# A change to a kernel

A Trainium2 kernel in Tile. Each change is traced through the code before it is run; then its result is given, and at the end why.

## The inputs

From the reference program:

~~~python
D_MODEL = 1024
BATCH = 1
SEQ = 256
DEPTH = 1
CHUNK = 64
CONV_CH = D_MODEL
CONV_K = 31
D_INNER = 2 * D_MODEL
HEAD_DIM = 64
N_HEADS = D_INNER // HEAD_DIM
N_GROUPS = 8
HEADS_PER_GROUP = N_HEADS // N_GROUPS
D_STATE = 128
SSM_CONV_K = 4
XBC_CH = D_INNER + 2 * N_GROUPS * D_STATE
FFN_HIDDEN = ((8 * D_MODEL // 3 + 255) // 256) * 256
RMS_EPS = 1e-6
LN_EPS = 1e-5
OFF_Z = 2 * CONV_CH
OFF_XBC = OFF_Z + D_INNER
OFF_DT = OFF_XBC + XBC_CH
OFF_GATE = OFF_DT + N_HEADS
IN_COLS = OFF_GATE + 2 * D_MODEL
LRU_HEADS = 16
LRU_HEAD_DIM = 64
D_LRU = LRU_HEADS * LRU_HEAD_DIM
SC_GROUPS = 8
SC_GROUP_DIM = 64
D_SC = SC_GROUPS * SC_GROUP_DIM
D_MIX = D_LRU + D_SC
D_IN = 2 * D_LRU + 3 * D_SC
LRU_CONV_WIDTH = 4
SC_CONV_WIDTH = 3
RG_C = 8.0
D_FF = 3 * D_MODEL
FFN_CONV_WIDTH = 3
EPS = 1e-6
_drawn_inputs = setup_inputs
def setup_inputs(seed=0):
    out = dict(first_inputs(seed))
    for name, value in second_inputs(seed + 1).items():
        if name != "x":
            out[name + "_2"] = value
    return out
def setup_inputs(seed=0):
    import zlib
    import numpy as np
    out = dict(_drawn_inputs(seed))
    spreads = {}
    factors = {'gate_b': 8.0,
     'glu_b': 4.783,
     'conv_ln_b': 5.726,
     'conv_pw_b': 3.452,
     'ssm_conv_b': 2.689,
     'norm1_g_2': 5.926,
     'lru_conv_b_2': 27.568,
     'lru_ba_2': 64.0,
     'lru_bx_2': 64.0,
     'norm2_g_2': 46.376,
     'final_g_2': 7.493}
    for name, (base, spread) in spreads.items():
        noise = np.random.default_rng([zlib.crc32(name.encode()), seed]).standard_normal(out[name].shape)
        drawn = base * np.exp(spread * noise) if base else spread * noise
        out[name] = jnp.asarray(drawn.astype(out[name].dtype))
    for name, factor in factors.items():
        out[name] = (out[name] * factor).astype(out[name].dtype)
    return out
~~~

## The kernel

This version passes the check below.

~~~python
from collections import deque
from contextlib import ExitStack, contextmanager
from functools import partial
import concourse.bass as bass
import concourse.tile as tile
from concourse import mybir
from concourse._compat import with_exitstack
F32 = mybir.dt.float32
F32R = mybir.dt.float32r
BF16 = mybir.dt.bfloat16
AF = mybir.ActivationFunctionType
ALU = mybir.AluOpType
PSUM = bass.MemoryType.PSUM
P = 128
T = 256
DM = 1024
FH = 2816
DFF = 3072
RMS_EPS = 1e-6
LN_EPS = 1e-5
OFF_Z, OFF_XBC, OFF_DT, OFF_GATE = 2048, 4096, 8192, 8224
AHEAD = 1
WARM = 8
DTLATE = 15.0
WHOLE = (0, 14, 38, 40)
ROUNDS = 1
VERBOSE = 0
MIX = 1.0
PIECE = 4
THIN = (56, 57, 58, 90, 91, 92, 110, 111, 112)
REST = 3.0
FINE = 1
UBUFS = 30
NPROD = (4, 4, 4, 4)
LATER = 200.0
RATE = 1.5
DELAY = 2
XLATE = 0.0
SOON = 20.0
TOL = 100.0
TABLE_US = 8.0
COLS = [
    ("mix_pre_g", 8), ("glu_b", 16), ("conv_dw_w", 31 * 8), ("conv_dw_b", 8),
    ("conv_ln_g", 8), ("conv_ln_b", 8), ("conv_pw_b", 8), ("ssm_conv_w", 4 * 32),
    ("ssm_conv_b", 32), ("gate_b", 16), ("d_skip", 16), ("ssm_norm_g", 16),
    ("dt_bias", 1), ("a_log", 1),
    ("lru_conv_w_2", 4 * 8), ("lru_conv_b_2", 8), ("lru_ba_2", 8), ("lru_bx_2", 8),
    ("lru_lambda_2", 8), ("sc_conv_w_2", 3 * 4), ("ffn_conv_w_2", 3 * 48),
]
COFF, _n = {}, 0
for _name, _w in COLS:
    COFF[_name] = _n
    _n += _w
NCOL = _n
K8 = [(0, 4), (4, 4)]
K12 = [(8, 4), (0, 4), (4, 4)]
K22 = [(0, 2)] + [(k, 4) for k in range(2, 22, 4)]
K24 = [(k, 4) for k in range(0, 24, 4)]
K_ID, K_LOW, K_MASK, K_E, K_SEL, K_N = 0, 128, 256, 384, 416, 432
def free_size(ap):
    n = 1
    for d in ap.shape[1:]:
        n *= d
    return n
def cost_ns(eng, method, args, kw):
    out = args[0]
    n = free_size(out)
    if eng == "pe":
        if method == "transpose":
            return 0.8333 * n
        lhs = args[1]
        if lhs.dtype == BF16:
            return 0.4167 * n
        if lhs.dtype == F32R:
            return (0.4167 if n >= 256 else 1.6667) * n
        return (1.6667 if free_size(lhs) > 64 else 0.9) * n
    if eng == "act":
        t = (51 if args[1].space == PSUM else 93) + 0.8333 * n
        t += 93 * sum(isinstance(kw.get(k), bass.AP) for k in ("bias", "scale"))
        return t + (92 if "accum_out" in kw else 0)
    if eng == "dve":
        if method == "scalar_tensor_tensor":
            return (129 if isinstance(args[2], bass.AP) else 67) + 1.042 * n
        if method == "tensor_scalar":
            return (129 if isinstance(args[2], bass.AP) else 67) + 0.52 * n
        if method in ("tensor_copy", "memset"):
            return 67 + 0.52 * n
        return 67 + (6.3 if method == "reciprocal" else 1.042) * n
    return 100 + 0.9 * n
class Op:
    __slots__ = ("i", "eng", "ns", "calls", "prio", "deps", "tiles", "func", "dma")
class Recorder:
    LATENCY = 130.0
    TABLES = {AF.Exp: 1, AF.Sigmoid: 2, AF.Silu: 3, AF.Gelu_apprx_tanh: 4, AF.Sqrt: 5}
    def __init__(self, nc):
        self.nc, self.ops, self.clock, self.offset, self.group = nc, [], 0.0, 0.0, None
        self.seen, self.open = {}, False
        self.tensors = {}
    def engine(self, key, eng):
        return Engine(self, key, eng)
    @contextmanager
    def shift(self, us):
        old, self.offset = self.offset, self.offset + us
        yield
        self.offset = old
    @contextmanager
    def block(self):
        self.open, self.group = True, None
        yield
        self.open, self.group = False, None
    def region(self, ap):
        t = ap.tensor
        row = 1
        for d in t.shape[1:]:
            row *= d
        if ap.space == PSUM:
            return (0, 128, 0, row)
        p, f = divmod(ap.offset, row)
        last = f + sum((n - 1) * s for s, n in ap.ap[1:])
        return (p, p + ap.ap[0][1], f, last + 1)
    def add(self, key, eng, method, args, kw):
        outs = [args[0]] + ([kw["accum_out"]] if "accum_out" in kw else [])
        ins = [x for x in (*args[1:], *(v for k, v in kw.items() if k != "accum_out")) if isinstance(x, bass.AP)]
        dma = method == "dma_start"
        ns = 60.0 if dma else cost_ns(key, method, args, kw)
        if self.open and self.group is not None:
            op = self.group
            op.ns += ns
        else:
            op = Op()
            op.i, op.eng, op.ns, op.calls, op.deps, op.tiles = len(self.ops), key, ns, [], set(), set()
            op.prio = self.clock + self.offset
            op.func = args[2] if key == "act" and not dma else None
            op.dma = 0
            self.ops.append(op)
            self.group = op
        if dma:
            op.dma = 4 * free_size(args[0]) * args[0].shape[0]
        op.calls.append((eng, method, args, kw))
        if key == "pe":
            self.clock += ns / 1000
        for aps, w in ((ins, False), (outs, True)):
            for ap in aps:
                t = ap.tensor
                if not hasattr(t, "tag_meta"):
                    continue
                self.tensors[t.name] = t
                op.tiles.add(t.name)
                r = self.region(ap)
                kept = []
                for o, q, ow in self.seen.setdefault(t.name, []):
                    hit = q[0] < r[1] and r[0] < q[1] and q[2] < r[3] and r[2] < q[3]
                    if hit and (w or ow) and o != op.i:
                        op.deps.add(o)
                    inside = r[0] <= q[0] and q[1] <= r[1] and r[2] <= q[2] and q[3] <= r[3]
                    if not (w and inside):
                        kept.append((o, q, ow))
                if (op.i, r, w) not in kept:
                    kept.append((op.i, r, w))
                self.seen[t.name] = kept
    def links(self):
        ops = self.ops
        self.succ = [[] for _ in ops]
        for o in ops:
            for d in o.deps:
                self.succ[d].append(o.i)
        self.uses, self.order, self.where = {}, {}, {}
        for o in ops:
            for t in sorted(o.tiles):
                if t not in self.uses:
                    self.where[t] = self.tensors[t].tag
                    self.order.setdefault(self.where[t], []).append(t)
                self.uses[t] = self.uses.get(t, 0) + 1
    def place(self, prio):
        ops, succ, where = self.ops, self.succ, self.where
        n = len(ops)
        users, order = dict(self.uses), {k: list(v) for k, v in self.order.items()}
        slots = {}
        for t, tag in where.items():
            slots.setdefault(tag, [(0.0, k, ()) for k in range(self.tensors[t].tag_meta.bufs)])
        wait = [len(o.deps) for o in ops]
        ready, end, start = [0.0] * n, [0.0] * n, [0.0] * n
        self.after = [[] for _ in ops]
        placed, mine_of, touched, number = set(), {}, {}, 1000
        free, able = {}, {}
        for o in ops:
            able.setdefault(o.eng, set())
            free[o.eng] = 0.0
            if not wait[o.i]:
                able[o.eng].add(o.i)
        table, dma_free = 0, 0.0
        out = []
        def slot_time(new):
            s = 0.0
            for tag in {where[t] for t in new}:
                mine = [t for t in new if where[t] == tag]
                earlier = min(order[tag].index(t) for t in mine)
                if len(slots[tag]) < earlier + len(mine):
                    return None
                s = max(s, sorted(slots[tag])[len(mine) - 1][0])
            return s
        while len(out) < n:
            best = None
            for e, ids in able.items():
                cand = []
                low = None
                for i in ids:
                    s = max(free[e], ready[i])
                    if best is not None and s > best[0] + TOL:
                        continue
                    if low is not None and s > low + TOL:
                        continue
                    new = [t for t in ops[i].tiles if t not in placed]
                    if new:
                        q = slot_time(new)
                        if q is None:
                            continue
                        s = max(s, q)
                    if low is None or s < low:
                        low = s
                    cand.append((s, i))
                pick = None
                for s, i in cand:
                    if s <= low + TOL:
                        p = prio[i]
                        if e == "act" and self.TABLES.get(ops[i].func, table) != table:
                            p += TABLE_US
                        if pick is None or (p, i) < pick[:2]:
                            pick = (p, i, s)
                if pick and (best is None or pick[2] < best[0]):
                    best = (pick[2], pick[1], e)
            if best is None:
                raise RuntimeError("no instruction can be placed")
            s, i, e = best
            o = ops[i]
            ns = o.ns
            if e == "act":
                f = self.TABLES.get(o.func)
                if f is not None and f != table:
                    table, ns = f, ns + 1283
                elif o.func == AF.Tanh and table in (0, 5):
                    table, ns = 1, ns + 1283
            start[i], free[e] = s, s + ns
            end[i] = s + ns
            if o.dma:
                dma_free = max(dma_free, s + 1500) + o.dma / 360
                end[i] = dma_free + 500
            able[e].discard(i)
            for t in o.tiles - placed:
                placed.add(t)
                tag = where[t]
                k = min(slots[tag])
                slots[tag].remove(k)
                order[tag].remove(t)
                for j in k[2]:
                    self.after[j].append(i)
            for t in o.tiles:
                users[t] -= 1
                touched.setdefault(t, []).append(i)
                if not users[t]:
                    number += 1
                    slots[where[t]].append((max(end[j] for j in touched[t]) + 50, number, tuple(touched[t])))
            for j in succ[i]:
                lat = 0.0 if ops[j].eng == e == "pe" else self.LATENCY
                ready[j] = max(ready[j], end[i] + lat)
                wait[j] -= 1
                if not wait[j]:
                    able[ops[j].eng].add(j)
            out.append(o)
        self.span, self.start, self.end_of = max(end), start, end
        return out
    def latest(self):
        ops, late, cursor = self.ops, {}, {}
        for o in sorted(ops, key=lambda o: (-self.end_of[o.i], -o.i)):
            t = cursor.get(o.eng, self.span)
            for j in self.succ[o.i]:
                t = min(t, late[j] - (0.0 if ops[j].eng == o.eng == "pe" else self.LATENCY))
            for j in self.after[o.i]:
                if j in late:
                    t = min(t, late[j] - 50)
            hold = self.end_of[o.i] - self.start[o.i]
            late[o.i] = t - hold
            cursor[o.eng] = t - (60.0 if o.dma else hold)
        return [late[o.i] / 1000 for o in ops]
    def schedule(self):
        self.links()
        prio = [o.prio for o in self.ops]
        best, out = None, None
        for k in range(ROUNDS):
            got = self.place(prio)
            if VERBOSE: print(k, self.span)
            if best is None or self.span < best:
                best, out, keep = self.span, got, (self.start, self.end_of)
            late = self.latest()
            prio = [MIX * l + (1 - MIX) * p for l, p in zip(late, prio)]
        self.span, (self.start, self.end_of) = best, keep
        return out
    def issue(self, call):
        eng, method, args, kw = call
        return getattr(eng, method)(*args, **kw)
    def run(self, tc):
        with tc.manual_schedule():
            for o in self.schedule():
                for call in o.calls:
                    self.issue(call)
class Engine:
    def __init__(self, rec, key, eng):
        self.rec, self.key, self.eng = rec, key, eng
    def __getattr__(self, method):
        return partial(self.put, method)
    def put(self, method, *args, **kw):
        self.rec.add(self.key, self.eng, method, args, kw)
@with_exitstack
def block_kernel(ctx: ExitStack, tc: tile.TileContext, a: dict, out: bass.AP):
    nc = tc.nc
    rec = Recorder(nc)
    act, dve, pe = rec.engine("act", nc.scalar), rec.engine("dve", nc.vector), rec.engine("pe", nc.tensor)
    sync, pool = rec.engine("sp", nc.sync), rec.engine("pool", nc.gpsimd)
    cp = ctx.enter_context(tc.tile_pool(name="cp", bufs=1))
    wp = ctx.enter_context(tc.tile_pool(name="wp", bufs=3))
    hp = ctx.enter_context(tc.tile_pool(name="hp", bufs=4))
    bp = ctx.enter_context(tc.tile_pool(name="bp", bufs=7))
    tp = ctx.enter_context(tc.tile_pool(name="tp", bufs=9))
    sp = ctx.enter_context(tc.tile_pool(name="sp", bufs=16))
    cvp = ctx.enter_context(tc.tile_pool(name="cvp", bufs=4))
    prp = ctx.enter_context(tc.tile_pool(name="prp", bufs=2))
    up = ctx.enter_context(tc.tile_pool(name="up", bufs=UBUFS))
    pa = ctx.enter_context(tc.tile_pool(name="pa", bufs=4, space=PSUM))
    pm = ctx.enter_context(tc.tile_pool(name="pm", bufs=4, space=PSUM))
    cnt = [0]
    def nm(s):
        cnt[0] += 1
        return f"{s}{cnt[0]}"
    def u(dt=F32, shape=(P, 2, T)):
        return up.tile(list(shape), dt, tag="u", name=nm("u"))
    def big(dt=F32, shape=(P, DM)):
        return bp.tile(list(shape), dt, tag="b", name=nm("b"))
    def row(dt=F32, shape=(64, T)):
        return tp.tile(list(shape), dt, tag="t", name=nm("t"))
    def small(n):
        return sp.tile([P, n], F32, tag="s", name=nm("s"))
    def acc():
        return pa.tile([P, 2, T], F32, tag="acc", name=nm("acc"))
    def misc(shape=(P, 2, T), dt=F32):
        return pm.tile(list(shape), dt, tag="m", name=nm("m"))
    def flat(t):
        return t.rearrange("p a b -> p (a b)")
    units = []
    def cols_unit(w, k0, nk, c0):
        units.append((nk, [(slice(0, 512), w[k0 * P:(k0 + nk) * P, c0:c0 + 512])]))
    def pair_unit(w, k0, nk, c0, c1):
        units.append((nk, [
            (slice(0, 256), w[k0 * P:(k0 + nk) * P, c0:c0 + 256]),
            (slice(256, 512), w[k0 * P:(k0 + nk) * P, c1:c1 + 256]),
        ]))
    w_in, w_in_2 = a["w_in"], a["w_in_2"]
    for g in range(4):
        for k in (0, 4):
            pair_unit(w_in, k, 4, 256 * g, 1024 + 256 * g)
    def w_in_group(c):
        for k in (0, 4):
            cols_unit(w_in, k, 4, c)
    for g in range(4):
        w_in_group(OFF_XBC + 2048 + 512 * g)
    for g in range(4):
        w_in_group(OFF_Z + 512 * g)
        w_in_group(OFF_XBC + 512 * g)
    for g in range(4):
        w_in_group(OFF_GATE + 512 * g)
    for g in range(2):
        for k in (0, 4, 8, 12):
            cols_unit(a["ssm_out_w"], k, 4, 512 * g)
    for g in range(2):
        for k in (0, 4):
            cols_unit(a["conv_pw_w"], k, 4, 512 * g)
    for k in (0, 4):
        for c in range(2):
            cols_unit(a["w_out"], k, 4, 512 * c)
    for g in range(11):
        for k in (0, 4):
            pair_unit(a["w_gate_up"], k, 4, 256 * g, FH + 256 * g)
    for k, n in K22:
        for c in range(2):
            cols_unit(a["w_down"], k, n, 512 * c)
    for c in (1024, 0, 512, 2560, 3072, 2048, 1536):
        for k in (0, 4):
            cols_unit(w_in_2, k, 4, c)
    for k, n in K12:
        for c in range(2):
            cols_unit(a["w_out_2"], k, n, 512 * c)
    for g in range(12):
        for k in (0, 4):
            pair_unit(a["w_up_2"], k, 4, 256 * g, DFF + 256 * g)
    for k, n in K24:
        for c in range(2):
            cols_unit(a["w_down_2"], k, n, 512 * c)
    wt = {}
    fine = set(THIN)
    issued, taken = [0], [0]
    def ahead(n):
        while issued[0] < min(n, len(units)):
            i = issued[0]
            nk, parts = units[i]
            raw = wp.tile([P, 4, 512], F32, tag="raw", name=f"raw{i}")
            if i in WHOLE:
                n = 2 if i == 0 else nk
                for k in range(0, nk, n):
                    for cs, src in parts:
                        sync.dma_start(raw[:, k:k + n, cs], src[k * P:(k + n) * P].rearrange("(k p) c -> p k c", p=P))
                wt[i] = (raw, None, nk)
                issued[0] += 1
                continue
            hi = wp.tile([P, 4, 512], F32R, tag="hi", name=f"hi{i}")
            lo = wp.tile([P, 4, 512], F32R, tag="lo", name=f"lo{i}")
            for cs, src in parts:
                sync.dma_start(raw[:, :nk, cs], src.rearrange("(k p) c -> p k c", p=P))
            n = PIECE if issued[0] not in fine else FINE
            for k in range(0, nk, n):
                ks = slice(k, min(k + n, nk))
                act.activation(hi[:, ks], raw[:, ks], AF.Copy)
                dve.tensor_tensor(lo[:, ks], raw[:, ks], hi[:, ks].bitcast(F32), ALU.subtract)
            wt[i] = (hi, lo, nk)
            issued[0] += 1
    def take():
        i = taken[0]
        taken[0] += 1
        ahead(i + 1 + AHEAD)
        return wt.pop(i)
    def fit(o, x):
        return o.rearrange("p (t n) -> p t n", t=2) if len(x.shape) == 3 else o
    def half(x, t):
        return x[:, t] if len(x.shape) == 3 else x[:, t * P:(t + 1) * P]
    steps, credit = deque(), [0.0]
    def hook():
        credit[0] += RATE
        while steps and credit[0] >= 1.0:
            steps.popleft()()
            credit[0] -= 1.0
        credit[0] = min(credit[0], RATE)
    def mm3(ps, lh, ll, rh, rl, start, stop):
        pe.matmul(ps, lh, rh, start=start, stop=False, skip_group_check=True)
        pe.matmul(ps, ll, rh, start=False, stop=False, skip_group_check=True)
        pe.matmul(ps, lh, rl, start=False, stop=stop, skip_group_check=True)
    def a_group(h, nu, hw=None):
        ps = (acc(), acc())
        for i in range(nu):
            hi, lo, nk = take()
            last = i == nu - 1
            if lo is None:
                for k in range(nk):
                    for b in range(2):
                        with rec.block():
                            for c in (2 * b, 2 * b + 1):
                                pe.matmul(ps[b][:, c % 2], hi[:, k, c * P:(c + 1) * P], hw[4 * i + k],
                                          start=i == 0 and k == 0 and c % 2 == 0, stop=last and k == nk - 1, skip_group_check=True)
                    hook()
                continue
            for c in range(4):
                cs = slice(c * P, (c + 1) * P)
                o = fit(ps[c // 2][:, c % 2], h[0][0])
                with rec.block():
                    for k in range(nk):
                        hh, hl = h[4 * i + k]
                        s0 = i == 0 and k == 0 and c % 2 == 0
                        pe.matmul(o, hi[:, k, cs], hh, start=s0, stop=False, skip_group_check=True)
                        pe.matmul(o, hi[:, k, cs], hl, start=False, stop=False, skip_group_check=True)
                with rec.block():
                    for k in range(nk):
                        pe.matmul(o, lo[:, k, cs], h[4 * i + k][0], start=False, stop=last and k == nk - 1, skip_group_check=True)
                hook()
        return ps
    def b_part(o, w, h, k0, t, first, last):
        hi, lo, nk = w
        with rec.block():
            for k in range(nk):
                hh, hl = h[k0 + k]
                pe.matmul(o, half(hh, t), hi[:, k], start=first and k == 0, stop=False, skip_group_check=True)
                pe.matmul(o, half(hl, t), hi[:, k], start=False, stop=False, skip_group_check=True)
        with rec.block():
            for k in range(nk):
                pe.matmul(o, half(h[k0 + k][0], t), lo[:, k], start=False, stop=last and k == nk - 1, skip_group_check=True)
    def b_pair(h):
        w = [take(), take()]
        ps = [flat(acc()) for _ in range(2)]
        for t in range(2):
            for i in range(2):
                b_part(ps[t], w[i], h, 4 * i, t, i == 0, i == 1)
        return ps
    def b_all(h, k_units, done):
        ps = [[flat(acc()) for _ in range(2)] for _ in range(2)]
        for i, (k0, _) in enumerate(k_units[:-1]):
            for c in range(2):
                w = take()
                for t in range(2):
                    b_part(ps[t][c], w, h, k0, t, i == 0, False)
        w = [take(), take()]
        warm = small(1)
        act.activation(warm, w[0][0][:, 0, 0:1].bitcast(F32), AF.Sqrt, scale=0.0)
        for t in range(2):
            for c in range(2):
                b_part(ps[t][c], w[c], h, k_units[-1][0], t, False, True)
            done(t, ps[t])
    def split(src):
        hi, lo = u(F32R), u(F32R)
        act.activation(hi, src, AF.Copy)
        dve.tensor_tensor(lo, src, hi.bitcast(F32), ALU.subtract)
        return [(hi[:, i], lo[:, i]) for i in range(2)]
    def new_h():
        hi, lo = [[hp.tile([P, 2, 4, P], F32R, tag="h", name=nm("h")) for _ in range(2)] for _ in range(2)]
        return hi, lo, [(hi[k // 4][:, :, k % 4], lo[k // 4][:, :, k % 4]) for k in range(8)]
    xt = [big(), big()]
    kc = cp.tile([P, K_N], F32, name="kc")
    pc = cp.tile([P, NCOL], F32, name="pc")
    sync.dma_start(kc[:, :P], a["consts"][:, :P])
    act.dma_start(xt[0], a["x"][:P, :])
    sync.dma_start(xt[1], a["x"][P:, :])
    act.dma_start(pc[:, :8], a["cols"][:, :8])
    ahead(1)
    sync.dma_start(kc[:, P:], a["consts"][:, P:])
    sync.dma_start(pc[:, 8:], a["cols"][:, 8:])
    def col(name, i, rows=P):
        return pc[:rows, COFF[name] + i:COFF[name] + i + 1]
    ident = kc[:, K_ID:K_ID + P]
    low = kc[:, K_LOW:K_LOW + P]
    ones = cp.tile([P, P], F32, name="ones")
    dve.memset(ones, 1.0)
    eps = cp.tile([P, 3], F32, name="eps")
    dve.memset(eps[:, 0:1], RMS_EPS)
    dve.memset(eps[:, 1:2], LN_EPS)
    dve.memset(eps[:, 2:3], 4.0 * RMS_EPS)
    idb = cp.tile([P, P], BF16, name="idb")
    mkb = cp.tile([P, 2, P], BF16, name="mkb")
    er = cp.tile([64, 32], F32R, name="er")
    def rstd_of(ss, n, scale, e=0):
        sd, rs = small(n), small(n)
        act.activation(sd, ss, AF.Sqrt, bias=eps[:, e:e + 1], scale=scale)
        dve.reciprocal(rs, sd)
        return rs
    def sum_sq(dst, src):
        junk = u(F32, (P, 512))
        act.activation(junk, src, AF.Square, accum_out=dst)
    def norm_col(parts, e=0):
        ss, s1 = small(2), small(1)
        for c in range(2):
            sum_sq(ss[:, c:c + 1], parts[c])
        dve.tensor_tensor(s1, ss[:, 0:1], ss[:, 1:2], ALU.add)
        return rstd_of(s1, 1, 1.0 / DM, e)
    def diag(rs):
        d = row(F32, (P, P))
        dve.tensor_scalar(d, ident, rs, None, ALU.mult)
        return d
    def put_t(src, hi, lo, c, t, dg=None):
        ps = misc((P, 4, P))
        for k in range(4):
            x = src[:, k * P:(k + 1) * P]
            if dg is None:
                pe.transpose(ps[:, k], x, ident)
            else:
                pe.matmul(ps[:, k], x, dg, start=True, stop=True, skip_group_check=True)
        act.activation(hi[c][:, t], ps, AF.Copy)
        dve.tensor_tensor(lo[c][:, t], ps, hi[c][:, t].bitcast(F32), ALU.subtract)
    def softplus(dst, v, mk):
        e, rc, z, z2, q, mx = mk(), mk(), mk(), mk(), mk(), mk()
        act.activation(e, v, AF.Abs)
        act.activation(e, e, AF.Exp, scale=-1.0)
        dve.tensor_scalar(rc, e, 2.0, None, ALU.add)
        dve.reciprocal(rc, rc)
        dve.tensor_tensor(z, e, rc, ALU.mult)
        dve.tensor_tensor(z2, z, z, ALU.mult)
        dve.tensor_scalar(q, z2, 1.0 / 15.0, None, ALU.mult)
        for c in (13.0, 11.0, 9.0, 7.0, 5.0, 3.0):
            dve.scalar_tensor_tensor(q, q, 1.0 / c, z2, ALU.add, ALU.mult)
        dve.scalar_tensor_tensor(q, q, 1.0, z, ALU.add, ALU.mult)
        dve.tensor_scalar(mx, v, 0.0, None, ALU.max)
        dve.scalar_tensor_tensor(dst, q, 2.0, mx, ALU.mult, ALU.add)
    def load_row(name):
        r = big()
        sync.dma_start(r, a[name].to_broadcast([P, DM]))
        return r
    act.activation(small(1), eps[:, 0:1], AF.Sqrt)
    ps = acc()
    for _ in range(WARM):
        pe.matmul(ps[:, 0, :P], ones, ones, start=True, stop=True)
    hw = [big(F32, (P, 4, T)) for _ in range(2)]
    hh, hl = [[hp.tile([P, 4, T], F32R, tag="h", name=nm("h")) for _ in range(2)] for _ in range(2)]
    xp = [misc() for _ in range(4)]
    ss, s1 = small(3), small(1)
    act.activation(big(), xt[0], AF.Square, accum_out=ss[:, 0:1])
    sum_sq(ss[:, 1:2], xt[1][:, :512])
    dve.scalar_tensor_tensor(u(F32, (P, 512)), xt[1][:, 512:], 1.0, xt[1][:, 512:], ALU.mult, ALU.mult, accum_out=ss[:, 2:3])
    for t in range(2):
        for k in range(8):
            pe.transpose(xp[k // 2][:, k % 2, t * P:(t + 1) * P], xt[t][:, k * P:(k + 1) * P], ident)
    rs = [rstd_of(ss[:, 0:1], 1, 1.0 / DM)]
    dve.tensor_tensor(s1, ss[:, 1:2], ss[:, 2:3], ALU.add)
    rs.append(rstd_of(s1, 1, 1.0 / DM))
    rb = acc()
    for t in range(2):
        pe.matmul(rb[:, 0, t * P:(t + 1) * P], rs[t].to_broadcast([P, P]), ident, start=True, stop=True, skip_group_check=True)
    for i in range(4):
        xg = u()
        for c in range(2):
            g = col("mix_pre_g", 2 * i + c)
            if c:
                dve.tensor_scalar(xg[:, c], xp[i][:, c], g, None, ALU.mult)
            else:
                act.activation(xg[:, c], xp[i][:, c], AF.Copy, scale=g)
        j, ks = i // 2, slice(2 * i % 4, 2 * i % 4 + 2)
        dve.tensor_tensor(hw[j][:, ks], xg, rb[:, 0].unsqueeze(1).to_broadcast([P, 2, T]), ALU.mult)
        act.activation(hh[j][:, ks], hw[j][:, ks], AF.Copy)
        dve.tensor_tensor(hl[j][:, ks], hw[j][:, ks], hh[j][:, ks].bitcast(F32), ALU.subtract)
    h = [(hh[k // 4][:, k % 4], hl[k // 4][:, k % 4]) for k in range(8)]
    hw = [hw[k // 4][:, k % 4] for k in range(8)]
    with rec.shift(DTLATE):
        dve.tensor_copy(idb, ident)
        for r in range(2):
            dve.tensor_copy(mkb[:, r], kc[:, K_MASK:K_MASK + P])
        act.activation(er, kc[:64, K_E:K_E + 32], AF.Copy)
        wd, wdh, wdl = big(F32, (P, 8, P)), big(F32R, (P, 8, P)), big(F32R, (P, 8, P))
        pool.memset(wd, 0.0)
        for r in range(2):
            sync.dma_start(wd[:, :, 32 * r:32 * r + 32], w_in[:, OFF_DT:OFF_DT + 32].rearrange("(k p) c -> p k c", p=P))
        act.activation(wdh, wd, AF.Copy)
        dve.tensor_tensor(wdl, wd, wdh.bitcast(F32), ALU.subtract)
        ps = misc()
        for k in range(8):
            mm3(fit(ps[:, 0], h[k][0]), wdh[:, k], wdl[:, k], h[k][0], h[k][1], k == 0, k == 7)
        dv, dt, adt, acs = row(), row(), row(), row()
        act.activation(dv, ps[:64, 0], AF.Identity, bias=col("dt_bias", 0, 64))
        softplus(dt, dv, row)
        an = small(1)
        act.activation(an[:64], col("a_log", 0, 64), AF.Exp)
        dve.tensor_scalar(adt, dt, an[:64], -1.0, ALU.mult, ALU.mult)
        for c in range(2):
            cs = slice(c * P, (c + 1) * P)
            dve.tensor_tensor_scan(acs[:, cs], ones[:64], adt[:, cs], 0.0, ALU.mult, ALU.add)
        ah = row(F32R)
        act.activation(ah, acs, AF.Copy)
        st = cp.tile([64, 3, P], F32R, name="st")
        for seg, c in ((0, 1), (1, 0), (2, 1)):
            cs = slice(c * P, (c + 1) * P)
            dve.tensor_copy(st[:32, seg], ah[:32, cs].bitcast(F32))
            dve.tensor_tensor(st[32:64, seg], acs[32:64, cs], ah[32:64, cs].bitcast(F32), ALU.subtract)
        ps = misc((P, 6, 32))
        for i, (src, c) in enumerate(((dt, 0), (dt, 1), (acs, 1), (acs, 0), (adt, 0))):
            pe.transpose(ps[:, i], src[:32, c * P:(c + 1) * P], ident[:32, :32])
        tok = cp.tile([P, 5, 32], F32, name="tok")
        dve.tensor_copy(tok, ps[:, :5])
        bias = cp.tile([P, 3, 32], F32, name="bias")
        dve.tensor_scalar(bias[:, 0:2], tok[:, 2:4], -1.0, None, ALU.mult)
        ps = misc((P, 1, 32))
        pe.matmul(ps[:, 0], low, tok[:, 4], start=True, stop=True)
        dve.tensor_copy(bias[:, 2], ps[:, 0])
    cv, v = [], []
    def tap(k, ct):
        y, x = cv[ct // 2][:, ct % 2], v[ct // 2][:, ct % 2]
        w = col("conv_dw_w", 31 * ct + k)
        if k == 30:
            act.activation(y, x, AF.Identity, scale=w, bias=col("conv_dw_b", ct))
        else:
            s = 30 - k
            dve.scalar_tensor_tensor(y[:, s:], x[:, :T - s], w, y[:, s:], ALU.mult, ALU.add)
    def tap2(k, i):
        s = 30 - k
        pr = prp.tile([P, 2, T], F32, tag="pr", name=nm("pr"))
        for c in range(2):
            act.activation(pr[:, c, s:], v[i][:, c, :T - s], AF.Copy, scale=col("conv_dw_w", 31 * (2 * i + c) + k))
        dve.tensor_tensor(cv[i][:, :, s:], cv[i][:, :, s:], pr[:, :, s:], ALU.add)
    def conv_taps(i):
        cv.append(cvp.tile([P, 2, T], F32, tag="cv", name=nm("cv")))
        for k in range(30, -1, -1):
            if k < 30 and (k * NPROD[i]) // 30 != ((k + 1) * NPROD[i]) // 30:
                tap2(k, i)
            else:
                tap(k, 2 * i)
                tap(k, 2 * i + 1)
    for g in range(4):
        pv, pg = a_group(h, 2, hw)
        sg, vt = u(), u()
        for c in range(2):
            act.activation(sg[:, c], pg[:, c], AF.Sigmoid, bias=col("glu_b", 8 + 2 * g + c))
        for c in range(2):
            dve.scalar_tensor_tensor(vt[:, c], pv[:, c], col("glu_b", 2 * g + c), sg[:, c], ALU.add, ALU.mult)
        v.append(vt)
        with rec.shift(LATER):
            conv_taps(g)
    xbc = {}
    def xbc_group(g):
        for b, ps in enumerate(a_group(h, 2, hw)):
            y = u()
            for c in range(2):
                ct = 4 * g + 2 * b + c
                w = [col("ssm_conv_w", 4 * ct + k) for k in range(4)]
                act.activation(y[:, c], ps[:, c], AF.Identity, scale=w[3], bias=col("ssm_conv_b", ct))
            for k in (2, 1, 0):
                for c in range(2):
                    s = 3 - k
                    dve.scalar_tensor_tensor(y[:, c, s:], ps[:, c, :T - s], col("ssm_conv_w", 4 * (4 * g + 2 * b + c) + k),
                                             y[:, c, s:], ALU.mult, ALU.add)
            o = u()
            with rec.shift(XLATE):
                act.activation(o, y, AF.Silu)
            xbc[2 * g + b] = o
    live = {}
    def ssd_prep(g):
        xs = xbc[g]
        bt, ct = xbc[8 + g // 2][:, g % 2], xbc[12 + g // 2][:, g % 2]
        pg = misc((P, 512))
        pe.matmul(pg[:, 0:128], bt[:, P:], ct[:, P:], start=True, stop=True, skip_group_check=True)
        pe.matmul(pg[:, 128:384], bt[:, :P], ct, start=True, stop=True, skip_group_check=True)
        gs = u(F32, (P, 512))
        act.activation(gs[:, :384], pg[:, :384], AF.Copy)
        px = misc()
        for c in range(2):
            for s in range(2):
                pe.transpose(px[:, s, c * P:(c + 1) * P], xs[:, c, s * P:(s + 1) * P], ident)
        xd = u()
        for s in range(2):
            for r in range(4):
                hs = slice(64 * r, 64 * r + 64)
                act.activation(xd[:, s, hs], px[:, s, hs], AF.Copy, scale=tok[:, s, 4 * g + r:4 * g + r + 1])
        live[g] = (gs, xd)
    def ssd_a(g, r):
        hd = 4 * g + r
        pd = misc((P, 512))
        pe.matmul(pd[:, :384], er[:, hd:hd + 1].to_broadcast([64, P]), flat(st), start=True, stop=False, skip_group_check=True)
        pe.matmul(pd[:, :256], idb, flat(mkb), start=False, stop=True, skip_group_check=True)
        d = u(F32, (P, 512))
        for i in range(3):
            ss = slice(i * P, (i + 1) * P)
            act.activation(d[:, ss], pd[:, ss], AF.Exp, bias=bias[:, i, hd:hd + 1])
        dve.tensor_tensor(d[:, :384], d[:, :384], live[g][0][:, :384], ALU.mult)
        live[g, r] = d
    def ssd_b(g, r):
        if r == 0:
            live[g, "y"] = misc()
        py, xd, m = live[g, "y"], live[g][1], live.pop((g, r))
        o = py[64 * (r % 2):64 * (r % 2) + 64, r // 2]
        hs = slice(64 * r, 64 * r + 64)
        pe.matmul(o, xd[:, 0, hs], m[:, 128:384], start=True, stop=False, skip_group_check=True)
        pe.matmul(o[:, P:], xd[:, 1, hs], m[:, 0:128], start=False, stop=True, skip_group_check=True)
    def ssd_end(g):
        xs, py = xbc[g], live.pop((g, "y"))
        live.pop(g)
        for c in range(2):
            dve.scalar_tensor_tensor(xs[:, c], xs[:, c], col("d_skip", 2 * g + c), py[:, c], ALU.mult, ALU.add)
        dve.tensor_tensor(xs, xs, zt[g], ALU.mult)
    def ssd_steps(g):
        a, b = [partial(ssd_a, g, r) for r in range(4)], [partial(ssd_b, g, r) for r in range(4)]
        return [partial(ssd_prep, g), a[0], a[1], b[0], a[2], b[1], a[3], b[2], b[3], partial(ssd_end, g)]
    hy = [None] * 16
    def ssd_norm(g0):
        ps = misc()
        for g in range(g0, g0 + 4):
            sq = u()
            act.activation(sq, xbc[g], AF.Square)
            for c in range(2):
                pe.matmul(ps[:4, 0], kc[:, K_SEL + 4 * (g - g0):K_SEL + 4 * (g - g0) + 4], sq[:, c],
                          start=g == g0 and c == 0, stop=g == g0 + 3 and c == 1)
        sd, rs = row(F32, (4, T)), row(F32, (4, T))
        act.activation(sd, ps[:4, 0], AF.Sqrt, bias=eps[:4, 0:1], scale=1.0 / 256)
        dve.reciprocal(rs, sd)
        live["rs", g0] = rs
    def ssd_scale(g):
        pb = misc()
        pe.matmul(pb[:, 0], ident[:4, g % 4:g % 4 + 1].to_broadcast([4, P]), live["rs", g // 4 * 4], start=True, stop=True)
        for c in range(2):
            dve.scalar_tensor_tensor(xbc[g][:, c], xbc[g][:, c], col("ssm_norm_g", 2 * g + c), pb[:, 0], ALU.mult, ALU.mult)
        hy[2 * g:2 * g + 2] = split(xbc[g])
    gt = []
    half_b = small(16)
    dve.tensor_scalar(half_b, pc[:, COFF["gate_b"]:COFF["gate_b"] + 16], 0.5, None, ALU.mult)
    def gate_group(g):
        for b, ps in enumerate(a_group(h, 2, hw)):
            o = u()
            for c in range(2):
                act.activation(o[:, c], ps[:, c], AF.Tanh, scale=0.5, bias=half_b[:, 4 * g + 2 * b + c:4 * g + 2 * b + c + 1])
            if g < 2:
                act.activation(o, o, AF.Identity, bias=ones[:, 0:1])
            gt.append(o)
    zt = []
    def z_group(g):
        for ps in a_group(h, 2, hw):
            z = u()
            act.activation(z, ps, AF.Silu)
            zt.append(z)
    for g in range(4, 8):
        xbc_group(g)
    for g in range(4):
        z_group(g)
        xbc_group(g)
        steps.extend([lambda: None] * DELAY + ssd_steps(2 * g) + ssd_steps(2 * g + 1))
        if g % 2 == 1:
            steps.append(partial(ssd_norm, 2 * g - 2))
            steps.extend(partial(ssd_scale, i) for i in range(2 * g - 2, 2 * g + 2))
    for g in range(4):
        gate_group(g)
    while steps:
        steps.popleft()()
    ps = misc()
    for ct in range(8):
        pe.matmul(ps[:, 0], ones, cv[ct // 2][:, ct % 2], start=ct == 0, stop=ct == 7)
    mu = row(F32, (P, T))
    act.activation(mu, ps[:, 0], AF.Copy, scale=1.0 / DM)
    ps = misc()
    for i in range(4):
        dve.tensor_tensor(cv[i], cv[i], mu.unsqueeze(1).to_broadcast([P, 2, T]), ALU.subtract)
        sq = u()
        act.activation(sq, cv[i], AF.Square)
        for c in range(2):
            pe.matmul(ps[:, 0], ones, sq[:, c], start=i == 0 and c == 0, stop=i == 3 and c == 1)
    sd, rs = row(F32, (P, T)), row(F32, (P, T))
    act.activation(sd, ps[:, 0], AF.Sqrt, bias=eps[:, 1:2], scale=1.0 / DM)
    dve.reciprocal(rs, sd)
    hc = []
    for i in range(4):
        dve.tensor_tensor(cv[i], cv[i], rs.unsqueeze(1).to_broadcast([P, 2, T]), ALU.mult)
        for c in range(2):
            act.activation(cv[i][:, c], cv[i][:, c], AF.Silu, scale=col("conv_ln_g", 2 * i + c), bias=col("conv_ln_b", 2 * i + c))
        hc.extend(split(cv[i]))
    for g in range(2):
        for b, ps in enumerate(a_group(hy, 4, [xbc[k // 2][:, k % 2] for k in range(16)])):
            o = gt[4 + 2 * g + b]
            dve.scalar_tensor_tensor(o, o, 1.0, ps, ALU.add, ALU.mult)
    hm = []
    for g in range(2):
        for b, ps in enumerate(a_group(hc, 2, [cv[k // 2][:, k % 2] for k in range(8)])):
            i = 2 * g + b
            o = gt[i]
            for c in range(2):
                dve.scalar_tensor_tensor(o[:, c], ps[:, c], col("conv_pw_b", 2 * i + c), o[:, c], ALU.add, ALU.mult)
            dve.tensor_tensor(o, o, gt[4 + i], ALU.add)
            hm.extend(split(o))
    def load_rows(*names):
        return [load_row(n) for n in names]
    def mixed_in(post, pre, x, e=0):
        pg, g = load_rows(post, pre)
        xg = [big(), big()]
        for t in range(2):
            dve.tensor_tensor(xg[t], x[t], g, ALU.mult)
        dve.tensor_tensor(g, pg, g, ALU.mult)
        hi, lo, h = new_h()
        rn = [None, None]
        def done(t, ps):
            with rec.shift(-SOON):
                rs = norm_col(ps, e)
                for c in range(2):
                    cs = slice(512 * c, 512 * c + 512)
                    y = u(F32, (P, 512))
                    dve.scalar_tensor_tensor(y, ps[c], rs, g[:, cs], ALU.mult, ALU.mult)
                    dve.tensor_tensor(xg[t][:, cs], xg[t][:, cs], y, ALU.add)
                    put_t(xg[t][:, cs], hi, lo, c, t)
            with rec.shift(REST):
                for c in range(2):
                    cs = slice(512 * c, 512 * c + 512)
                    y = u(F32, (P, 512))
                    dve.scalar_tensor_tensor(y, ps[c], rs, pg[:, cs], ALU.mult, ALU.mult)
                    dve.tensor_tensor(x[t][:, cs], x[t][:, cs], y, ALU.add)
                rn[t] = norm_col([x[t][:, :512], x[t][:, 512:]])
        return done, h, rn
    done, h, rn = mixed_in("mix_post_g", "ffn_pre_g", xt, 2)
    b_all(hm, K8, done)
    f = []
    for g in range(11):
        ps = b_pair(h)
        sg = u()
        for t in range(2):
            act.activation(sg[:, t], ps[t][:, :T], AF.Silu, scale=rn[t])
            dve.scalar_tensor_tensor(sg[:, t], ps[t][:, T:], rn[t], sg[:, t], ALU.mult, ALU.mult)
        pf = misc()
        for c in range(2):
            for t in range(2):
                pe.transpose(pf[:, c, t * P:(t + 1) * P], sg[:, t, c * P:(c + 1) * P], ident)
        f.extend(split(pf))
    c8, lam = small(8), small(8)
    dve.tensor_scalar(lam, pc[:, COFF["lru_lambda_2"]:COFF["lru_lambda_2"] + 8], -1.0, None, ALU.mult)
    softplus(c8, lam, lambda: small(8))
    dve.tensor_scalar(c8, c8, -8.0, None, ALU.mult)
    done, h, rn = mixed_in("ffn_post_g", "norm1_g_2", xt)
    b_all(f, K22, done)
    bd = []
    for w in range(2):
        for i in range(2):
            t_ = u(F32, (P, 4, P))
            sync.dma_start(t_, a["lru_w"][w, 4 * i:4 * i + 4].rearrange("k p c -> p k c"))
            bd.append(t_)
    def gate_half():
        ps = b_pair(h)
        o = [u(F32, (P, 512)) for _ in range(2)]
        for t in range(2):
            act.activation(o[t], ps[t], AF.Gelu_apprx_tanh, scale=rn[t])
        return o
    gg = [gate_half()]
    rb = row(F32, (P, T))
    ps = misc()
    for t in range(2):
        pe.matmul(ps[:, 0, t * P:(t + 1) * P], ones, diag(rn[t]), start=True, stop=True, skip_group_check=True)
    dve.tensor_copy(rb, ps[:, 0])
    rb2 = row(F32, (P, T))
    dve.tensor_tensor(rb2, rb, rb, ALU.mult)
    def both(r):
        return r.unsqueeze(1).to_broadcast([P, 2, T])
    xl = []
    for g in range(2):
        for b, ps in enumerate(a_group(h, 2)):
            z, y = u(), u()
            dve.tensor_tensor(z, ps, both(rb), ALU.mult)
            for c in range(2):
                ct = 4 * g + 2 * b + c
                act.activation(y[:, c], z[:, c], AF.Identity, scale=col("lru_conv_w_2", 4 * ct + 3), bias=col("lru_conv_b_2", ct))
            for k in (2, 1, 0):
                for c in range(2):
                    s = 3 - k
                    dve.scalar_tensor_tensor(y[:, c, s:], z[:, c, :T - s], col("lru_conv_w_2", 4 * (4 * g + 2 * b + c) + k),
                                             y[:, c, s:], ALU.mult, ALU.add)
            xl.append(y)
    la, ea, hx = [None] * 4, [None] * 4, []
    def lru_gates(i):
        pr, pi = misc(), misc()
        for c in range(2):
            ct = 2 * i + c
            pe.matmul(pr[:, c], bd[ct // 4][:, ct % 4], xl[i][:, c], start=True, stop=True, skip_group_check=True)
            pe.matmul(pi[:, c], bd[2 + ct // 4][:, ct % 4], xl[i][:, c], start=True, stop=True, skip_group_check=True)
        r, ig = u(), u()
        for c in range(2):
            act.activation(r[:, c], pr[:, c], AF.Sigmoid, bias=col("lru_ba_2", 2 * i + c))
            act.activation(ig[:, c], pi[:, c], AF.Sigmoid, bias=col("lru_bx_2", 2 * i + c))
        dve.tensor_tensor(xl[i], xl[i], ig, ALU.mult)
        dve.tensor_tensor(r, r, c8[:, 2 * i:2 * i + 2].unsqueeze(2).to_broadcast([P, 2, T]), ALU.mult)
        la[i] = r
    def lru_decay(i):
        e, a2 = u(), u()
        act.activation(e, la[i], AF.Exp)
        act.activation(la[i], la[i], AF.Tanh)
        act.activation(a2, e, AF.Square)
        dve.scalar_tensor_tensor(la[i], a2, 1.0, la[i], ALU.add, ALU.mult)
        ea[i] = e
    def lru_input(i):
        act.activation(la[i], la[i], AF.Sqrt, scale=-1.0)
        dve.tensor_tensor(xl[i], xl[i], la[i], ALU.mult)
        for c in range(2):
            dve.tensor_tensor_scan(la[i][:, c], ea[i][:, c], xl[i][:, c], 0.0, ALU.mult, ALU.add)
    def lru_out(i):
        pg = misc()
        for c in range(2):
            k = (2 * i + c) % 4
            for t in range(2):
                pe.transpose(pg[:, c, t * P:(t + 1) * P], gg[i // 2][t][:, k * P:(k + 1) * P], ident)
        dve.tensor_tensor(la[i], la[i], pg, ALU.mult)
        hx.extend(split(la[i]))
    for i in range(4):
        steps.append(partial(lru_gates, i))
    for i in range(4):
        steps.append(partial(lru_decay, i))
    for i in range(4):
        steps.append(partial(lru_input, i))
    cc = []
    for ps in a_group(h, 2):
        o = u()
        dve.tensor_tensor(o, ps, both(rb2), ALU.mult)
        cc.append(o)
    cy = []
    for b, ps in enumerate(a_group(h, 2)):
        dve.tensor_tensor(cc[b], ps, cc[b], ALU.mult)
        y = u()
        for c in range(2):
            ct = 2 * b + c
            act.activation(y[:, c], cc[b][:, c], AF.Identity, scale=col("sc_conv_w_2", 3 * ct + 2))
            for k in (1, 0):
                s = 2 - k
                dve.scalar_tensor_tensor(y[:, c, s:], cc[b][:, c, :T - s], col("sc_conv_w_2", 3 * ct + k), y[:, c, s:], ALU.mult, ALU.add)
        cy.append(y)
    hs = []
    for b, ps in enumerate(a_group(h, 2)):
        dve.tensor_tensor(cy[b], ps, cy[b], ALU.mult)
        dve.tensor_tensor(cy[b], cy[b], both(rb), ALU.mult)
        hs.extend(split(cy[b]))
    gg.append(gate_half())
    while steps:
        steps.popleft()()
    for i in range(4):
        lru_out(i)
    hx = hx + hs
    hi, lo, h = new_h()
    gr, = load_rows("norm2_g_2")
    def done2(t, ps):
        with rec.shift(-SOON):
            xg = big()
            for c in range(2):
                cs = slice(512 * c, 512 * c + 512)
                dve.tensor_tensor(xt[t][:, cs], ps[c], xt[t][:, cs], ALU.add)
            rs = norm_col([xt[t][:, :512], xt[t][:, 512:]])
            for c in range(2):
                cs = slice(512 * c, 512 * c + 512)
                dve.tensor_tensor(xg[:, cs], xt[t][:, cs], gr[:, cs], ALU.mult)
            d = diag(rs)
            for c in range(2):
                put_t(xg[:, 512 * c:512 * c + 512], hi, lo, c, t, d)
    b_all(hx, K12, done2)
    f = []
    for g in range(12):
        if g == 0:
            ps, pt = b_pair(h), [misc(), misc()]
            for t in range(2):
                y = u(F32, (P, 512))
                act.activation(y, ps[t], AF.Copy)
                for b in range(2):
                    for c in range(2):
                        pe.transpose(pt[b][:, c, t * P:(t + 1) * P], y[:, (2 * b + c) * P:(2 * b + c + 1) * P], ident)
            ps = pt
        else:
            ps = a_group(h, 2)
        ys = []
        for b in range(2):
            y = u()
            for c in range(2):
                act.activation(y[:, c], ps[b][:, c], AF.Identity, scale=col("ffn_conv_w_2", 3 * (24 * b + 2 * g + c) + 2))
            for k in (1, 0):
                for c in range(2):
                    s = 2 - k
                    dve.scalar_tensor_tensor(y[:, c, s:], ps[b][:, c, :T - s], col("ffn_conv_w_2", 3 * (24 * b + 2 * g + c) + k),
                                             y[:, c, s:], ALU.mult, ALU.add)
            ys.append(y)
        act.activation(ys[0], ys[0], AF.Gelu_apprx_tanh)
        dve.tensor_tensor(ys[0], ys[0], ys[1], ALU.mult)
        f.extend(split(ys[0]))
    gr, = load_rows("final_g_2")
    def done3(t, ps):
        y = big()
        with rec.shift(-SOON):
            for c in range(2):
                cs = slice(512 * c, 512 * c + 512)
                dve.tensor_tensor(xt[t][:, cs], ps[c], xt[t][:, cs], ALU.add)
            rs = norm_col([xt[t][:, :512], xt[t][:, 512:]])
            for c in range(2):
                cs = slice(512 * c, 512 * c + 512)
                dve.tensor_tensor(y[:, cs], xt[t][:, cs], gr[:, cs], ALU.mult)
            act.activation(y[:, :512], y[:, :512], AF.Copy, scale=rs)
            act.dma_start(out[t * P:(t + 1) * P, :512], y[:, :512])
            dve.tensor_scalar(y[:, 512:], y[:, 512:], rs, None, ALU.mult)
            sync.dma_start(out[t * P:(t + 1) * P, 512:], y[:, 512:])
    b_all(f, K24, done3)
    rec.run(tc)
_BIG = ["w_in", "conv_pw_w", "ssm_out_w", "w_out", "w_gate_up", "w_down", "w_in_2", "w_out_2", "w_up_2", "w_down_2"]
_ROWS = ["mix_post_g", "ffn_pre_g", "ffn_post_g", "norm1_g_2", "norm2_g_2", "final_g_2"]
_TAPS = {"conv_dw_w": 31, "ssm_conv_w": 4, "lru_conv_w_2": 4, "sc_conv_w_2": 3, "ffn_conv_w_2": 3}
def kernel(**inputs):
    import numpy as _np
    import concourse.bacc as _bacc
    import concourse.tile as _tile
    from concourse import mybir as _mybir
    from concourse.bass_utils import run_bass_kernel_spmd as _run
    ins = {k: _np.asarray(v) for k, v in inputs.items()}
    arrays = {"x": ins["x"].reshape(T, DM)}
    for n in _BIG:
        arrays[n] = ins[n][0]
    for n in _ROWS:
        arrays[n] = ins[n].reshape(1, DM)
    cols = _np.zeros((P, NCOL), _np.float32)
    for n, w in COLS:
        v = ins[n].reshape(ins[n].shape[1:])
        o = COFF[n]
        if n in _TAPS:
            k = _TAPS[n]
            cols[:, o:o + w] = v.reshape(k, w // k, P).transpose(2, 1, 0).reshape(P, w)
        elif n in ("dt_bias", "a_log"):
            cols[:32, o] = v
            cols[32:64, o] = v
        elif n == "d_skip":
            cols[:, o:o + w] = _np.repeat(v, 64).reshape(w, P).T
        else:
            cols[:, o:o + w] = v.reshape(w, P).T
    arrays["cols"] = cols
    lru = _np.zeros((2, 8, P, P), _np.float32)
    for i, n in enumerate(("lru_wa_2", "lru_wx_2")):
        w = ins[n][0]
        for b in range(8):
            lru[i, b, :64, :64] = w[2 * b]
            lru[i, b, 64:, 64:] = w[2 * b + 1]
    arrays["lru_w"] = lru
    i = _np.arange(P)
    k = _np.zeros((P, K_N), _np.float32)
    k[:, K_ID:K_ID + P] = i[:, None] == i[None, :]
    k[:, K_LOW:K_LOW + P] = i[:, None] > i[None, :]
    k[:, K_MASK:K_MASK + P] = _np.where(i[:, None] > i[None, :], -1e30, 0.0)
    k[:, K_E:K_E + 32] = (i[:, None] % 32) == _np.arange(32)[None, :]
    for g in range(4):
        k[:, K_SEL + 5 * g] = 1.0
    arrays["consts"] = k
    nc = _bacc.Bacc("TRN2", target_bir_lowering=False, num_devices=1)
    aps, feed = {}, {}
    for n, v in arrays.items():
        v = _np.ascontiguousarray(v)
        feed[f"in_{n}"] = v
        aps[n] = nc.dram_tensor(f"in_{n}", v.shape, _mybir.dt.from_np(v.dtype), kind="ExternalInput").ap()
    o = nc.dram_tensor("out_0", (T, DM), F32, kind="ExternalOutput").ap()
    with _tile.TileContext(nc) as tc:
        block_kernel(tc, aps, o)
    r = _run(nc, [feed], core_ids=[0])
    return r.results[0]["out_0"].reshape(1, T, DM)
~~~

## The check

Each version is built for the chip and then run in the instruction-level simulator with its race detector on. The run must end, and the outputs must be finite and agree with the reference within bounds. A version can fail by a data race, a semaphore race, a deadlock, NaN or inf, wrong values, a read of memory that it has not written, or a refusal by the build. The simulator fills memory that was never written with NaN and refuses most reads of bytes that still belong to an earlier tile. Tile gives a tile its slot at its first write; tiles of one tag take their slots in the order in which the code first writes them, while other ready work may be reordered; a deadlock over slots is found when the kernel is built.

## Change 1, to the kernel above

~~~diff
--- before.py
+++ after.py
@@ -114,10 +114,25 @@
         for d in t.shape[1:]:
             row *= d
         if ap.space == PSUM:
-            return (0, 128, 0, row)
+            return (0, 128, ((0, row),))
         p, f = divmod(ap.offset, row)
-        last = f + sum((n - 1) * s for s, n in ap.ap[1:])
-        return (p, p + ap.ap[0][1], f, last + 1)
+        dims, starts = [(n, s) for s, n in ap.ap[1:]], [f]
+        while dims and len(starts) * dims[0][0] <= 16:
+            n, s = dims.pop(0)
+            starts = [x + i * s for x in starts for i in range(n)]
+        size, out = 1 + sum((n - 1) * s for n, s in dims), []
+        for x in sorted(starts):
+            if out and x <= out[-1][1]:
+                out[-1] = (out[-1][0], max(out[-1][1], x + size))
+            else:
+                out.append((x, x + size))
+        return (p, p + ap.ap[0][1], tuple(out))
+    @staticmethod
+    def hit(a, b):
+        return a[0] < b[1] and b[0] < a[1] and any(x < v and u < y for x, y in a[2] for u, v in b[2])
+    @staticmethod
+    def inside(a, b):
+        return b[0] <= a[0] and a[1] <= b[1] and all(any(u <= x and y <= v for u, v in b[2]) for x, y in a[2])
     def add(self, key, eng, method, args, kw):
         outs = [args[0]] + ([kw["accum_out"]] if "accum_out" in kw else [])
         ins = [x for x in (*args[1:], *(v for k, v in kw.items() if k != "accum_out")) if isinstance(x, bass.AP)]
@@ -149,11 +164,9 @@
                 r = self.region(ap)
                 kept = []
                 for o, q, ow in self.seen.setdefault(t.name, []):
-                    hit = q[0] < r[1] and r[0] < q[1] and q[2] < r[3] and r[2] < q[3]
-                    if hit and (w or ow) and o != op.i:
+                    if (w or ow) and o != op.i and self.hit(q, r):
                         op.deps.add(o)
-                    inside = r[0] <= q[0] and q[1] <= r[1] and r[2] <= q[2] and q[3] <= r[3]
-                    if not (w and inside):
+                    if not (w and self.inside(q, r)):
                         kept.append((o, q, ow))
                 if (op.i, r, w) not in kept:
                     kept.append((op.i, r, w))
~~~

### Trace

1. The diff, hunk by hunk.
- Hunk 1, `region`: the PSUM return becomes `(0, 128, ((0, row),))`. The SBUF return becomes a partition range plus a tuple of free intervals. Leading dims are unrolled while `len(starts) * dims[0][0] <= 16`, the remaining dims give `size`, and touching intervals are merged. New static methods `hit` and `inside`.
- Hunk 1, `add`: `op.deps.add(o)` and the pruning of `self.seen` call `self.hit(q, r)` and `self.inside(q, r)`.
- No instruction, operand, tile, tag, pool size or semaphore line changes. `deps` feeds `links`, `place` and so the order in which `run` issues calls under `tc.manual_schedule()`.

2. Are the intervals a cover of the elements touched? Offsets and steps count elements.
- `raw[:, :nk, cs]` of a `pair_unit`, nk=4, `cs = slice(0, 256)`: dims (4,512),(256,1). 1×4 ≤ 16 pops; 4×256 stops. starts 0, 512, 1024, 1536, size 256. The second part starts at 256, 768, 1280, 1792.
- `hi[c][:, t]` on `[P, 2, 4, P]`: dims (4,128),(128,1), starts 512t+0..384, merged by `x <= out[-1][1]` to (512t, 512t+512), as before.
- `hi[k // 4][:, :, k % 4]`: dims (2,512),(128,1); for k%4=1, (128,256) and (640,768).
- `pc[:, :8]`: dim (8,1) pops entirely, `dims` is empty, size 1, eight starts merge to (0,8). `col` gives (f, f+1).
- `both(rb)`: dims (2,0),(256,1), starts 0, 0, merged to (0,256). The `c8` broadcast: (2,1),(256,0), size 1, merged to (2i, 2i+2). `er[:, hd:hd + 1].to_broadcast([64, P])`: (128,0) is not popped, size 1.
Every element is a start plus at most `size`−1, so the cover is complete; only untouched gaps leave the region.

3. Can the merge shrink an interval? `starts` is sorted and the end is `max(out[-1][1], x + size)`; ends only grow. The value is a tuple of tuples, so `(op.i, r, w) not in kept` still compares.

4. Does `inside` drop a record that is still needed? It requires each interval of the old record q within one interval of the new write r. Exactness needs r to have no gaps inside an interval, which fails only when an unpopped dim is strided. The writes with strides: `raw[:, k:k + n, cs]` (n ≤ 4), `wd[:, :, 32 * r:32 * r + 32]` (8 ≤ 16 pops, 8×32 stops, intervals (128k+32r, +32)), `cv[i][:, :, s:]` (2 pops), `hw[j][:, ks]`, `hi[:, ks]` (contiguous). In each the last remaining dim has step 1. A dropped record also hits r, so r depends on it before it goes. The new test keeps records the bounding box used to drop: `pool.memset(wd, 0.0)` at (0,1024) stays in the list, and `act.activation(wdh, wd, AF.Copy)` hits the memset and both DMAs.

5. Which edges disappear, and is each reader still tied to its writer?
- The two `sync.dma_start(raw[:, :nk, cs], ...)` of a pair unit lose their write-write edge; the bytes are disjoint by step 2. `act.activation(hi[:, ks], raw[:, ks], AF.Copy)` reads (0,2048) for PIECE 4, or (512k, 512k+512) for THIN units 56–58 and 110–112, and hits both.
- Unit 0 in WHOLE, n=2: four DMAs, k=0 and 2, two parts. k=0 part 0 writes (0,256),(512,768); part 1 (256,512),(768,1024). The matmul operand `hi[:, k, c * P:(c + 1) * P]` for k=1, c=2 is (768,896): hits part 1 of k=0, its writer. k=3, c=0 is (1536,1664): hits part 0 of k=2.
- The two `wd` DMAs (columns 0–31 and 32–63 of each 128) become independent; both keep the edge to the memset.
- `lo[:, k, cs]`, `tok[:, s, ...]`, `bias[:, i, hd:hd + 1]` are single runs, unchanged.

6. The convolution chain. `tap2` with k=22, s=8: the two activations write `pr[:, 0, 8:]` (8,256) and `pr[:, 1, 8:]` (264,512). The add reads `pr[:, :, s:]` as exactly those two intervals and updates `cv[i][:, :, s:]` likewise. The first `tap(30, ct)` writes (256c, 256c+256). It is not inside (8,256) so its record stays; each later `y[:, s:]` overlaps every earlier write of its half, down to k=0 with s=30. The chain per half stays serial, and columns below s of `pr` are neither written nor read.

7. `new_h` readers. `put_t` writes `hi[c][:, t]` for t=0 and t=1. In `a_group`, `hh` = `hi[k // 4][:, :, k % 4]` has one interval in each half, so both writes are hit. In `b_part`, `half(hh, t)` is one run inside half t, the same as under the old formula. No needed edge is gone here.

8. PSUM. The region stays the whole tile on 128 partitions, and `hit` on ((0,row),) against itself is true for any pair with a write. The Trainium skill's page "PSUM — Partial Sum Buffer" states that a `first_mm` matmul clears the written-bits of its whole bank on the 32-partition quadrants it writes, so the order among `start=` matmuls matters. In `a_group`, c=0 has `s0` true and c=1 follows with start false into the same tile; both write the tile, so the edge holds. `ssd_a`, `ssd_b` and the `rb` matmuls are chained the same way. Read-read pairs of two engines on one bank carry no recorder edge; Tile serialises those within a tensor in any issue order.

9. Semaphores. The kernel holds no `then_inc` or `wait_ge`; Tile derives waits from the accesses in issue order. Steps 4–8 exclude a true dependence issued backwards.

10. Can the changed timing stall placement or slots? Fewer edges shift start times, so `place` may yield another order. `slot_time` returns None when `len(slots[tag]) < earlier + len(mine)`, reserving free slots for tiles earlier in code order, and a slot returns only at `if not users[t]`. For tag `raw` (3 slots): two DMAs of one tile now compete on `sp`; the first placed takes the slot, the second has `new` empty. The earliest unplaced op in code order has all deps placed; its new tile is first in `order[tag]`, and any later tile placed ahead of it left a slot free for it. Release times of later tiles that hold slots depend on data flow that cannot be run fully by hand; the reservation rule covers each tag alone. The emitted order is one in which every tile found a free slot, which Tile can follow. The body of `manual_schedule` is not printed.

11. Numbers. Each output element sees the same operations in the same order: accumulations in PSUM and in `cv` remain chained, and the freed pairs are DMAs to disjoint bytes.

12. Weighing. No certain fault was found. The riskiest new freedom is the unordered pair of DMAs into `raw` and `wd`, closed by `self.hit(q, r)` on the whole-range readers together with records that `inside` no longer drops. The remaining risk is a slot stall from the altered order, which would stop the build; the guard in `slot_time` makes it unlikely. The forecast is a pass.

Verdict before the run: it passes the check (chance of passing: 90 in 100).

### Result

The version passed the check.

## Why change 1 passed

A near version read memory that it had not written, or went out of bounds:

~~~text
RuntimeError: Attempt to read data for sbuf tensor kc_90 (id: 8) accessed memory that's uninitialized
~~~

From that version to this one:

~~~diff
--- before.py
+++ after.py
@@ -117,5 +117,5 @@
             return (0, 128, ((0, row),))
         p, f = divmod(ap.offset, row)
-        dims, starts = list(ap.ap[1:]), [f]
+        dims, starts = [(n, s) for s, n in ap.ap[1:]], [f]
         while dims and len(starts) * dims[0][0] <= 16:
             n, s = dims.pop(0)
~~~

`deps` fixes the order in which `run` issues calls, so `region` must cover every element an access touches. Entries of `ap.ap` are [step, count], as the Trainium skill's page "SBUF — State Buffer" writes them. The new loop unpacks `n, s = dims.pop(0)`, count first. `[(n, s) for s, n in ap.ap[1:]]` supplies that swap.

With it, `sync.dma_start(kc[:, P:], ...)` has count 304 and step 1. Since 304 > 16 nothing pops, and the write is recorded as (128,432). The readers `kc[:, K_MASK:K_MASK + P]` (256,384) and `kc[:64, K_E:K_E + 32]` (384,416) hit it and are placed after it.

The near version's `list(ap.ap[1:])` reads step 1 as the count. The dim pops, `size` is 1, and the write shrinks to (128,129). The two readers become (256,257) and (384,385), so they get no edge and can be issued before the DMA. The message reports an uninitialized read of `kc_90` and names no instruction. The reader is likely the copy into `er` or into `mkb`.

The rule comes from the code: a reader gets an edge to its writer only if their recorded intervals overlap. The passing version was simulated; a chip run is not run.

The trace in hindsight. The forecast was right. Step 2 decided it by computing intervals count first, though it never named the swap or tested `kc`.

Step 1 puts the `add` change in hunk 1; it is the second hunk. Step 4's "records the bounding box used to drop" holds in `cv`: at k=29 the old box (1,512) of `tap2`'s add dropped the (256,512) record of `tap(30, ct)`, which the new test keeps. Its example, the `wd` memset, is false. The old boxes were (0,928) and (32,960), and neither contains (0,1024). Step 12's "records that `inside` no longer drops" is false for `raw` and `wd`, where the old test dropped none of the write records.

Step 11's "the freed pairs are DMAs to disjoint bytes" is too narrow. Unit 0's matmul reading (512,640) also loses its edge to part 1's DMA, old box (256,1024).

Steps 9 and 10 rested on the unprinted `manual_schedule`. The pass settles the slot-stall doubt for this order.

To carry over. When a dependency tracker's region function is rewritten, check each unpacking of `ap.ap` against [step, count]. Compute one long contiguous write and a reader that starts inside it, and confirm they still overlap.
